# A change to a kernel

A Trainium2 kernel in Tile for eight cores. Each change is traced through the code before it is run; then its result is given, and at the end why.

## The inputs

From the reference program:

~~~python
D_MODEL = 2048
BATCH = 1
SEQ = 512
DEPTH = 2
N_REC = (DEPTH + 1) // 2
N_ATT = DEPTH // 2
RG_WIDTH = 2048
RG_HEADS = 8
RG_BLOCK = RG_WIDTH // RG_HEADS
CONV_WIDTH = 4
RG_C = 8.0
HG_HEADS = 16
HG_DK = 128
HG_DV = 128
HG_QK = HG_HEADS * HG_DK
HG_WIDTH = HG_HEADS * HG_DV
HG_CHUNK = 64
REC_IN = 2 * RG_WIDTH + 2 * HG_QK + 2 * HG_WIDTH
REC_OUT = RG_WIDTH + HG_WIDTH
REC_SPLITS = (RG_WIDTH, 2 * RG_WIDTH, 2 * RG_WIDTH + HG_QK,
              2 * RG_WIDTH + 2 * HG_QK, 2 * RG_WIDTH + 2 * HG_QK + HG_WIDTH)
ATT_HEADS = 8
ATT_DH = 128
ATT_QK = ATT_HEADS * 2 * ATT_DH
ATT_WIDTH = ATT_HEADS * 2 * ATT_DH
ATT_IN = 2 * ATT_QK + 2 * ATT_WIDTH
ATT_SPLITS = (ATT_QK, 2 * ATT_QK, 2 * ATT_QK + ATT_WIDTH)
ATT_BLOCK = 128
ROPE_DIM = ATT_DH // 4
ROPE_THETA = 500000.0
NORM_EPS = 1e-6
SUBLN_EPS = 1e-5
kernel_name = 'hybrid_rglru_hgrn2_diffattn'
_drawn_inputs = setup_float32
def setup_float32(seed: int = 0) -> dict:
    key = jax.random.key(0)
    ks = jax.random.split(key, 24)
    f32 = jnp.float32
    def nrm(k, shape, scale):
        return jax.random.normal(k, shape, f32) * scale
    u = jax.random.uniform(ks[10], (N_REC, RG_WIDTH), f32, 0.9, 0.999)
    a0 = u ** (1.0 / RG_C)
    rg_lambda = jnp.log(a0) - jnp.log1p(-a0)
    return {
        'x': nrm(ks[0], (BATCH, SEQ, D_MODEL), 1.0),
        'rec_norm': 1.0 + nrm(ks[1], (N_REC, D_MODEL), 0.01),
        'rec_w_in': nrm(ks[2], (N_REC, D_MODEL, REC_IN), D_MODEL ** -0.5),
        'rg_conv_w': nrm(ks[3], (N_REC, CONV_WIDTH, RG_WIDTH), CONV_WIDTH ** -0.5),
        'rg_conv_b': nrm(ks[4], (N_REC, RG_WIDTH), 0.01),
        'rg_w_gate_a': nrm(ks[5], (N_REC, RG_HEADS, RG_BLOCK, RG_BLOCK), RG_BLOCK ** -0.5),
        'rg_b_gate_a': nrm(ks[6], (N_REC, RG_WIDTH), 0.01),
        'rg_w_gate_x': nrm(ks[7], (N_REC, RG_HEADS, RG_BLOCK, RG_BLOCK), RG_BLOCK ** -0.5),
        'rg_b_gate_x': nrm(ks[8], (N_REC, RG_WIDTH), 0.01),
        'rg_lambda': rg_lambda,
        'hg_lb': nrm(ks[11], (N_REC, HG_QK), 0.5),
        'hg_out_norm': 1.0 + nrm(ks[12], (N_REC, HG_DV), 0.01),
        'rec_w_out': nrm(ks[13], (N_REC, REC_OUT, D_MODEL), REC_OUT ** -0.5),
        'att_norm': 1.0 + nrm(ks[14], (N_ATT, D_MODEL), 0.01),
        'att_w_in': nrm(ks[15], (N_ATT, D_MODEL, ATT_IN), D_MODEL ** -0.5),
        'att_q_norm': 1.0 + nrm(ks[16], (N_ATT, ATT_DH), 0.01),
        'att_k_norm': 1.0 + nrm(ks[17], (N_ATT, ATT_DH), 0.01),
        'att_lambda': nrm(ks[18], (N_ATT, 4, ATT_DH), 0.1),
        'att_sub_norm': 1.0 + nrm(ks[19], (N_ATT, 2 * ATT_DH), 0.01),
        'att_w_out': nrm(ks[20], (N_ATT, ATT_WIDTH, D_MODEL), ATT_WIDTH ** -0.5),
    }
def setup_float32(seed=0):
    import zlib
    import numpy as np
    out = dict(_drawn_inputs(seed))
    spreads = {}
    factors = {'rec_norm': 7.506,
     'rg_b_gate_a': 8.0,
     'rg_b_gate_x': 8.0,
     'hg_out_norm': 8.0,
     'att_norm': 8.0,
     'att_q_norm': 8.0,
     'att_k_norm': 8.0,
     'att_lambda': 2.699,
     'att_sub_norm': 8.0}
    for name, (base, spread) in spreads.items():
        noise = np.random.default_rng([zlib.crc32(name.encode()), seed]).standard_normal(out[name].shape)
        drawn = base * np.exp(spread * noise) if base else spread * noise
        out[name] = __import__('jax').numpy.asarray(drawn.astype(out[name].dtype))
    for name, factor in factors.items():
        out[name] = (out[name] * factor).astype(out[name].dtype)
    return out
def setup_inputs():
    return {k: jnp.asarray(v).astype(jnp.bfloat16) for k, v in setup_float32(0).items()}
~~~

## The kernel

This version passes the check below. Parts that the changes do not touch are left out, as marked.

~~~python
import math
import numpy as np
import concourse.bass as bass
from concourse import mybir
AF = mybir.ActivationFunctionType
OP = mybir.AluOpType
AX = mybir.AxisListType
BF = mybir.dt.bfloat16
F16 = mybir.dt.float16
F32 = mybir.dt.float32
U8 = mybir.dt.uint8
T = 512
D = 2048
GROUPS = [list(range(8))]
LAM_INIT = 0.8 - 0.6 * math.exp(-0.3)
HSCALE = 1.0 / 16.0
def input_shard_spec():
    ax = ("core_a", "core_b", "hbm")
    return {
        "rg_conv_w": (None, None, ax),
        "rg_conv_b": (None, ax),
        "rg_w_gate_a": (None, ax, None, None),
# ... lines 23 to 30 left out
def _level_masks():
# ... lines 32 to 39 left out
    for i, m in enumerate(ms):
        out[:, i, :, :] = np.tile(m.astype(np.uint8), (4, 1))[:, None, :]
    return out.reshape(128, 6 * 256)
def _rope_tables():
    half = 16
# ... lines 45 to 52 left out
def kernel(tc, ins, outs):
# ... lines 54 to 56 left out
    V, S, G, PE, SY = nc.vector, nc.scalar, nc.gpsimd, nc.tensor, nc.sync
    out = outs[0]
    x = ins["x"]
    ET = mybir.EngineType
# ... lines 61 to 67 left out
    pid = SY.partition_id()
    with contextlib.ExitStack() as es:
        cst = es.enter_context(tc.tile_pool(name="cst", bufs=1))
        wp = es.enter_context(tc.tile_pool(name="wp", bufs=1))
        psA = es.enter_context(tc.tile_pool(name="psA", bufs=4, space=bass.MemoryType.PSUM))
        psB = es.enter_context(tc.tile_pool(name="psB", bufs=4, space=bass.MemoryType.PSUM))
        l0 = es.enter_context(contextlib.ExitStack())
        w0 = l0.enter_context(tc.tile_pool(name="w0", bufs=1))
        def mm_ps():
            return psA.tile([128, 512], F32, name="mm", tag="mm")
        def aux_ps(dt=F32, n=512):
            return psB.tile([128, n], dt, name="aux", tag="aux")
        ident = cst.tile([128, 128], BF, name="ident")
        prow = cst.tile([48, 128], BF, name="prow")
        lamrow = cst.tile([2, 128], BF, name="lamrow")
        xt = [w0.tile([128, D], BF, name="xt", tag="s4", bufs=9) for _ in range(4)]
        w_in = ins["rec_w_in"]
        gw = {}
        def wload(name, gi, halves=1):
            w_t = wp.tile([128, 16, 256], BF, name=f"w_{name}", tag="w8", bufs=6)
            v = w_in[0, :, bass.ds(pid * 256 + gi * 2048, 256)].rearrange("(k p) c -> p k c", p=128)
            n = 16 // halves
            for i in range(halves):
                SY.dma_start(out=w_t[:, i * n:(i + 1) * n, :], in_=v[:, i * n:(i + 1) * n, :])
            gw[name] = w_t
        S.dma_start(out=ident[:], in_=c_eye[:, :])
        S.dma_start(out=prow[0:16, :], in_=ins["rec_norm"][0, :].rearrange("(k p) -> k p", p=128))
        S.dma_start(out=lamrow[:], in_=ins["rg_lambda"][0, :].rearrange("(m p) -> m p", p=128))
        for j in range(4):
            SY.dma_start(out=xt[j][:], in_=x[0, j * 128:(j + 1) * 128, :])
        wload("f", 3, halves=2)
        def vec_rows(r0, ap, n):
            SY.dma_start(out=prow[r0:r0 + n, :], in_=ap)
        vec_rows(16, ins["rg_conv_w"][0, :, :].rearrange("t (m p) -> (t m) p", p=128), 8)
        vec_rows(24, ins["rg_conv_b"][0, :].rearrange("(m p) -> m p", p=128), 2)
        vec_rows(26, ins["rg_b_gate_a"][0, :].rearrange("(m p) -> m p", p=128), 2)
        vec_rows(28, ins["rg_b_gate_x"][0, :].rearrange("(m p) -> m p", p=128), 2)
        vec_rows(30, ins["hg_out_norm"][0:1, :], 1)
        vec_rows(31, ins["att_norm"][0, :].rearrange("(m p) -> m p", p=128), 2)
        NR = 33
        wload("q", 2)
        lvlm = cst.tile([128, 6, 256], U8, name="lvlm")
        SY.dma_start(out=lvlm[:], in_=c_lvl[:, :].rearrange("p (a b) -> p a b", a=6))
        wload("x", 0)
        wga = cst.tile([128, 2, 256], BF, name="wga")
        wgx = cst.tile([128, 2, 256], BF, name="wgx")
        SY.dma_start(out=wga[:], in_=ins["rg_w_gate_a"][0, 0, :, :].rearrange("(k p) c -> p k c", p=128))
        SY.dma_start(out=wgx[:], in_=ins["rg_w_gate_x"][0, 0, :, :].rearrange("(k p) c -> p k c", p=128))
        wload("hg", 5)
        wload("rg", 1)
        wload("v", 4)
        xown = cst.tile([128, 4, 256], BF, name="xown")
        SY.dma_start(out=xown[:], in_=x[0, :, bass.ds(pid * 256, 256)].rearrange("(j p) c -> p j c", p=128))
        wo = wp.tile([128, 32, 256], BF, name="wo")
        SY.dma_start(out=wo[:, 0:16, :], in_=ins["rec_w_out"][0, 0:2048, :].rearrange("(k p) c -> p k c", p=128))
        SY.dma_start(out=wo[:, 16:32, :], in_=ins["rec_w_out"][0, 2048:4096, :].rearrange("(k p) c -> p k c", p=128))
        maskb_t = cst.tile([128, 128], BF, name="maskb_t")
        SY.dma_start(out=maskb_t[:], in_=c_maskb[:, :])
        rope = cst.tile([128, 4, 2, 32], F32, name="rope")
        SY.dma_start(out=rope[:], in_=c_rope[:, :].rearrange("p (a b c) -> p a b c", a=4, b=2))
        gqk = cst.tile([128, 2, 128], BF, name="gqk")
        for i, nm in enumerate(("att_q_norm", "att_k_norm")):
            SY.dma_start(out=gqk[:, i, :], in_=ins[nm][0, :].partition_broadcast(128))
        gsub = cst.tile([128, 256], BF, name="gsub")
        SY.dma_start(out=gsub[:], in_=ins["att_sub_norm"][0, :].partition_broadcast(128))
        alam = cst.tile([128, 4, 128], BF, name="alam")
        SY.dma_start(out=alam[:], in_=ins["att_lambda"][0, :, :].rearrange("a b -> (a b)").partition_broadcast(128).rearrange("p (a b) -> p a b", a=4))
        awo = wp.tile([128, 16, 256], BF, name="awo")
        SY.dma_start(out=awo[:], in_=ins["att_w_out"][0, :, :].rearrange("(k p) c -> p k c", p=128))
        w_at = ins["att_w_in"]
        ones_bf = cst.tile([128, 128], BF, name="ones_bf")
        V.memset(ones_bf[:], 1.0)
        wz = cst.tile([128, 512], BF, name="wz")
        V.memset(wz[:], 0.0)
        nhalf = cst.tile([128, 4], F32, name="nhalf")
        G.memset(nhalf[:], -0.5)
        def const_col(v, name):
            t_ = cst.tile([128, 1], F32, name=name)
            V.memset(t_[:], v)
            return t_
# ... lines 148 to 151 left out
        for _ in range(12):
            wps = mm_ps()
            PE.matmul(wps[:], lhsT=wz[:, 0:128], rhs=wz[:], start=True, stop=True)
        splr = cst.tile([2, 128], BF, name="splr")
        S.activation(splr[:], lamrow[:], AF.Softplus, scale=-1.0)
        p_ps = aux_ps(BF, 128)
        PE.transpose(p_ps[:, 0:16], prow[0:16, :], ident[0:16, 0:16])
        PE.transpose(p_ps[:, 16:18], splr[:], ident[0:2, 0:2])
        grec = cst.tile([128, 16], F32, name="grec")
        V.tensor_copy(grec[:], p_ps[:, 0:16])
        sp4 = cst.tile([128, 2], F32, name="sp4")
        V.tensor_scalar(sp4[:], p_ps[:, 16:18], 4.0, None, OP.mult)
        sp4n = cst.tile([128, 2], F32, name="sp4n")
        V.tensor_scalar(sp4n[:], p_ps[:, 16:18], -4.0, None, OP.mult)
        hTq = [wp.tile([128, 8, 512], F16, name=f"hT{i}", tag="h8", bufs=2) for i in range(2)]
        hT = [hTq[k // 8][:, k % 8, :] for k in range(16)]
        ss = cst.tile([128, 4, 2], F32, name="ss")
        rstd = cst.tile([128, 4], F32, name="rstd")
        sq1 = w0.tile([128, 1024], BF, name="sq1")
        sq2 = w0.tile([128, 1024], BF, name="sq2")
        diags = []
        for j in range(4):
            S.activation(sq1[:], xt[j][:, 0:1024], AF.Square, accum_out=ss[:, j, 0:1])
            V.scalar_tensor_tensor(sq2[:], xt[j][:, 1024:2048], 1.0, xt[j][:, 1024:2048], OP.mult, OP.mult, accum_out=ss[:, j, 1:2])
            ms = cst.tile([128, 1], F32, name=f"ms{j}")
            V.tensor_tensor(ms[:], ss[:, j, 0:1], ss[:, j, 1:2], OP.add)
            V.tensor_scalar(ms[:], ms[:], 1.0 / D, 1e-6, OP.mult, OP.add)
            G.tensor_tensor(rstd[:, j:j + 1], ms[:], nhalf[:, 0:1], OP.pow)
            dg = cst.tile([128, 128], F16, name=f"dg{j}")
            V.tensor_scalar(dg[:], ident[:], rstd[:, j:j + 1], None, OP.mult)
            diags.append(dg)
        Sall = w0.tile([128, 2, 2688], F16, name="Sall")
        G.memset(Sall[:], 0.0)
        for hf in range(2):
            for kb in range(8):
                tp = aux_ps()
                for q in range(2):
                    k = kb * 2 + q
                    for jj in range(2):
                        j = hf * 2 + jj
                        PE.matmul(tp[:, q * 256 + jj * 128:q * 256 + jj * 128 + 128], lhsT=xt[j][:, k * 128:(k + 1) * 128], rhs=diags[j][:], start=True, stop=True)
                for q in range(2):
                    k = kb * 2 + q
                    dst = hT[k][:, hf * 256:hf * 256 + 256]
                    if q == 0:
                        V.tensor_scalar(dst, tp[:, 0:256], grec[:, k:k + 1], None, OP.mult)
                    else:
                        S.activation(dst, tp[:, 256:512], AF.Copy, scale=grec[:, k:k + 1])
        def proj_cm(name, m, mid=None):
            ps = mm_ps()
            for k in range(16):
                if k == 8 and mid is not None:
                    mid()
                PE.matmul(ps[:], lhsT=gw[name][:, k, m * 128:(m + 1) * 128], rhs=hT[k][:], start=(k == 0), stop=(k == 15))
            return ps
        def big(name, dt=F32):
            return w0.tile([128, 1024], dt, name=name, tag="s4", bufs=9)
        def half(m):
            return slice(m * 512, (m + 1) * 512)
        Tt = big("Tt")
        KG = big("KG")
        for m in range(2):
            ps = proj_cm("f", m)
            S.activation(KG[:, half(m)], ps[:], AF.Sigmoid, scale=-1.0)
            S.activation(Tt[:, half(m)], ps[:], AF.Sigmoid)
        p_ps2 = aux_ps(BF, 128)
        PE.transpose(p_ps2[:, 0:NR], prow[0:NR, :], ident[0:NR, 0:NR])
        pc = cst.tile([128, NR], F32, name="pc")
        V.tensor_copy(pc[:], p_ps2[:, 0:NR])
        cw = lambda tap, m: pc[:, 16 + tap * 2 + m:17 + tap * 2 + m]
        cb = lambda m: pc[:, 24 + m:25 + m]
        hb = cst.tile([128, 4], F32, name="hb")
        V.tensor_scalar(hb[:], pc[:, 26:30], 0.5, None, OP.mult)
        gatt = cst.tile([128, 2], F32, name="gatt")
        V.tensor_scalar(gatt[:], pc[:, 31:33], HSCALE, None, OP.mult)
        qs = big("qs")
        QF = big("QF")
        qb = w0.tile([128, 1024], BF, name="qb", tag="mx", bufs=3)
        kb_ = w0.tile([128, 1024], BF, name="kb_", tag="mx", bufs=3)
        for m in range(2):
            ps = proj_cm("q", m)
            S.activation(qs[:, half(m)], ps[:], AF.Silu)
            V.tensor_tensor(QF[:, half(m)], qs[:, half(m)], Tt[:, half(m)], OP.mult)
            V.tensor_copy(kb_[:, half(m)], KG[:, half(m)])
            V.tensor_copy(qb[:, half(m)], qs[:, half(m)])
        acc = w0.tile([128, 256], F16, name="acc")
        Sv = Sall[:, :, 0:2560].rearrange("p h (i c) -> p h i c", c=640)
        Sv1 = Sall[:, :, 128:2688].rearrange("p h (i c) -> p h i c", c=1280)
        def small_level(idx, kt, qt):
# ... lines 241 to 250 left out
        def level_prep(h):
            n = 1024 // (2 * h)
            mx = w0.tile([128, 1024], BF, name="mxl", tag="mx", bufs=3)
# ... lines 254 to 258 left out
            if h < 256:
# ... lines 260 to 263 left out
                Tn = w0.tile([128, 512], F32, name="Tn", tag="Tn", bufs=2)
# ... lines 265 to 298 left out
        pend = []
        hs = [1, 2, 4, 8, 16, 32, 64, 128, 256]
        def level_step():
            if pend:
                level_mm(*pend.pop())
            if hs:
                h = hs.pop(0)
                pend.append((h, level_prep(h)))
        xc = [w0.tile([128, 512], F16, name=f"xc{m}") for m in range(2)]
        def conv(m, ps):
            cacc = w0.tile([128, 512], F32, name="cacc", tag="cacc", bufs=2)
            V.tensor_scalar(cacc[:], ps[:], cw(3, m), cb(m), OP.mult, OP.add)
            for sft in (1, 2):
                V.scalar_tensor_tensor(cacc[:, sft:], ps[:, 0:512 - sft], cw(3 - sft, m), cacc[:, sft:], OP.mult, OP.add)
            V.tensor_copy(xc[m][:, 0:3], cacc[:, 0:3])
            V.scalar_tensor_tensor(xc[m][:, 3:], ps[:, 0:509], cw(0, m), cacc[:, 3:], OP.mult, OP.add)
        def first_levels():
            level_step()
            small_level(0, kb_, qb)
        ps = proj_cm("x", 0, mid=first_levels)
        conv(0, ps)
        ps = proj_cm("x", 1, mid=level_step)
        conv(1, ps)
        level_step()
        sgh = [w0.tile([128, 512], F16, name=f"sgh{m}") for m in range(2)]
        for m in range(2):
            ps = proj_cm("hg", m, mid=level_step)
            S.activation(sgh[m][:], ps[:], AF.Silu)
            level_step()
        thr = big("thr")
        ix = big("ix")
        wt = big("wt")
        def gates(m):
            ps = mm_ps()
            for k in range(2):
                PE.matmul(ps[:], lhsT=wga[:, k, m * 128:(m + 1) * 128], rhs=xc[k][:], start=(k == 0), stop=(k == 1))
            S.activation(thr[:, half(m)], ps[:], AF.Tanh, scale=0.5, bias=hb[:, m:m + 1])
            ps = mm_ps()
            for k in range(2):
                PE.matmul(ps[:], lhsT=wgx[:, k, m * 128:(m + 1) * 128], rhs=xc[k][:], start=(k == 0), stop=(k == 1))
            S.activation(ix[:, half(m)], ps[:], AF.Tanh, scale=0.5, bias=hb[:, 2 + m:3 + m])
            S.activation(wt[:, half(m)], thr[:, half(m)], AF.Tanh, scale=sp4[:, m:m + 1], bias=sp4[:, m:m + 1])
            V.scalar_tensor_tensor(ix[:, half(m)], ix[:, half(m)], 1.0, xc[m][:], OP.add, OP.mult)
        gates(0)
        sgr = [w0.tile([128, 512], F16, name=f"sgr{m}") for m in range(2)]
        for m in range(2):
            ps = proj_cm("rg", m, mid=level_step)
            S.activation(sgr[m][:], ps[:], AF.Silu)
            if m == 0:
                gates(1)
            level_step()
        while pend or hs:
            level_step()
        for g in range(4):
            src = acc[32 * g:32 * g + 32, :].rearrange("p (h i c) -> p h i c", h=2, i=4)
            dst = Sv[32 * g:32 * g + 32, :, :, 32 * g:32 * g + 32]
            V.tensor_copy(dst, src)
        yall = [wp.tile([128, 8, 512], F16, name=f"yall{i}", tag="w8", bufs=6) for i in range(4)]
        class Coll:
            def __init__(self, dsts, **kw):
                self.st = contextlib.ExitStack()
                self.cc = self.st.enter_context(tc.collective(replica_groups=GROUPS, shared_outs=list(dsts), sems=len(dsts), **kw))
                self.dsts = list(dsts)
                self.i = 0
            def send(self, src, pat="R p f -> S p R f"):
                d, s = self.dsts[self.i], self.cc.sems[self.i]
                inc = self.cc.remote_dma_broadcast_einops(d, src, remote_sem=s, repeat=pat)
                self.cc.wait_inc(s, inc, acquire=[d])
                self.i += 1
            def close(self):
                self.st.close()
        YO = (2, 0, 3, 1)
        cy = Coll([yall[i][:] for i in YO])
        aw = {}
        def awload(name, gi):
            w_t = wp.tile([128, 16, 256], BF, name=f"aw_{name}", tag="w8", bufs=6)
            SY.dma_start(out=w_t[:], in_=w_at[0, :, bass.ds(pid * 256 + gi * 2048, 256)].rearrange("(k p) c -> p k c", p=128))
            aw[name] = w_t
        awload("q", 0)
        S.preload_act_table_set("natural_log_exp_and_others")
        ya = [w0.tile([128, 512], F16, name=f"ya{m}") for m in range(2)]
        yb = [w0.tile([128, 512], F16, name=f"yb{m}") for m in range(2)]
        def recur(m):
            l1 = w0.tile([128, 512], F32, name="l1", tag="rgt", bufs=4)
            l2 = w0.tile([128, 512], F32, name="l2", tag="rgt", bufs=4)
            a_ = w0.tile([128, 512], F32, name="a_", tag="rgt", bufs=4)
            h_ = w0.tile([128, 512], F32, name="h_", tag="rgt", bufs=4)
            S.activation(l1[:], wt[:, half(m)], AF.Ln, scale=0.5, bias=c_tiny[:])
            S.activation(l2[:], wt[:, half(m)], AF.Ln, scale=1.0, bias=c_one[:])
            V.tensor_tensor(l1[:], l1[:], l2[:], OP.subtract)
            S.activation(a_[:], thr[:, half(m)], AF.Exp, scale=sp4n[:, m:m + 1], bias=sp4n[:, m:m + 1])
            S.activation(l1[:], l1[:], AF.Exp, scale=0.5)
            V.tensor_tensor(l1[:], l1[:], ix[:, half(m)], OP.mult)
            V.tensor_tensor_scan(h_[:], a_[:], l1[:], 0.0, OP.mult, OP.add)
            V.tensor_tensor(ya[m][:], h_[:], sgr[m][:], OP.mult)
            cy.send(ya[m][:])
        vt = w0.tile([128, 2, 512], F16, name="vt")
        def vproj(hd):
            ps = mm_ps()
            for j in range(4):
                for k in range(16):
                    PE.matmul(ps[:, j * 128:j * 128 + 128], lhsT=hT[k][:, j * 128:(j + 1) * 128], rhs=gw["v"][:, k, hd * 128:(hd + 1) * 128], start=(k == 0), stop=(k == 15))
            S.activation(vt[:, hd, :], ps[:], AF.Copy)
        ops = [None, None]
        def av(hd):
            o_ps = mm_ps()
            for i in range(4):
                PE.matmul(o_ps[:, i * 128:512], lhsT=vt[:, hd, i * 128:(i + 1) * 128], rhs=Sall[:, hd, i * 640:i * 512 + 512], start=(i == 0), stop=(i == 3))
            ops[hd] = o_ps
        def hgout(hd):
            o_ps = ops[hd]
            osq = w0.tile([128, 512], BF, name="osq", tag="osq", bufs=2)
            S.activation(osq[:], o_ps[:], AF.Square)
            ssp = aux_ps()
            PE.matmul(ssp[:], lhsT=ones_bf[:], rhs=osq[:], start=True, stop=True)
            rs = w0.tile([128, 512], F32, name="hrs", tag="hrs", bufs=2)
            S.activation(rs[:], ssp[:], AF.Ln, scale=1.0 / 128, bias=c_hgeps[:])
            S.activation(rs[:], rs[:], AF.Exp, scale=-0.5)
            V.tensor_tensor(rs[:], rs[:], sgh[hd][:], OP.mult)
            V.scalar_tensor_tensor(yb[hd][:], o_ps[:], pc[:, 30:31], rs[:], OP.mult, OP.mult)
            cy.send(yb[hd][:])
        recur(0)
        vproj(0)
        av(0)
        hgout(0)
        recur(1)
        vproj(1)
        awload("k", 1)
        av(1)
        hgout(1)
        xp = [mm_ps() for _ in range(2)]
        for m in range(2):
            for j in range(4):
                PE.matmul(xp[m][:, j * 128:(j + 1) * 128], lhsT=xown[:, j, m * 128:(m + 1) * 128], rhs=ident[:], start=(j == 0), stop=False, skip_group_check=True)
        def oproj(pi, m, stop=False):
            for r in range(8):
                k = (16 if pi < 2 else 0) + 2 * r + (pi % 2)
                PE.matmul(xp[m][:], lhsT=wo[:, k, m * 128:(m + 1) * 128], rhs=yall[pi][:, r, :], start=False, stop=(stop and r == 7), skip_group_check=True)
        h1u = [cst.tile([128, 512], F16, name=f"h1u{m}") for m in range(2)]
        x1f = [cst.tile([128, 512], F32, name=f"x1f{m}") for m in range(2)]
        x1q = [cst.tile([128, 512], BF, name=f"x1q{m}") for m in range(2)]
        ssp1 = aux_ps()
        ssl = cst.tile([1, 512], F32, name="ssl")
        h1a = [wp.tile([128, 8, 512], F16, name=f"h1a{i}", tag="h8", bufs=2) for i in range(2)]
        ss8 = cst.tile([8, 512], F32, name="ss8")
        def x1_post(m):
            S.activation(h1u[m][:], xp[m][:], AF.Copy, scale=gatt[:, m:m + 1])
            ch.send(h1u[m][:])
            V.tensor_copy(x1f[m][:], xp[m][:])
            S.activation(x1q[m][:], xp[m][:], AF.Square)
        oproj(YO[0], 0)
        oproj(YO[0], 1)
        oproj(YO[1], 0)
        oproj(YO[1], 1)
        oproj(YO[2], 0)
        oproj(YO[3], 0, stop=True)
        cy.close()
        ch = Coll([h1a[0][:], h1a[1][:], ss8[:]])
        x1_post(0)
        oproj(YO[2], 1)
        oproj(YO[3], 1, stop=True)
        x1_post(1)
        for m in range(2):
            PE.matmul(ssp1[0:1, :], lhsT=ones_bf[:, 0:1], rhs=x1q[m][:], start=(m == 0), stop=(m == 1))
        S.activation(ssl[:], ssp1[0:1, :], AF.Copy)
        ch.send(ssl[:], "R p f -> S (R p) f")
        ch.close()
        l0.close()
        w1 = es.enter_context(tc.tile_pool(name="w1", bufs=1))
        awload("v", 2)
        awload("g", 3)
        x1tok = w1.tile([128, 4, 256], F32, name="x1tok")
        identf = w1.tile([128, 128], F32, name="identf")
        V.tensor_copy(identf[:], ident[:])
        for jp in range(2):
            ps = aux_ps()
            for jj in range(2):
                for m in range(2):
                    j = jp * 2 + jj
                    PE.transpose(ps[:, jj * 256 + m * 128:jj * 256 + m * 128 + 128], x1f[m][:, j * 128:(j + 1) * 128], identf[:])
            S.activation(x1tok[:, jp * 2:jp * 2 + 2, :], ps[:].rearrange("p (a b) -> p a b", a=2), AF.Copy)
        nlam = w1.tile([128, 1], F32, name="nlam")
        lprod = w1.tile([128, 2, 128], F32, name="lprod")
        lsum = w1.tile([128, 2], F32, name="lsum")
# ... lines 483 to 488 left out
        gsl = w1.tile([128, 256], F32, name="gsl")
        V.tensor_scalar(gsl[:], gsub[:], 1.0 - LAM_INIT, None, OP.mult)
        ones8 = w1.tile([8, 1], F32, name="ones8")
        V.memset(ones8[:], 1.0)
        qk_ps = [mm_ps() for _ in range(4)]
        def qkproj(i, j):
            for r in range(8):
                k = 2 * r + i
                lh = h1a[i][:, r, j * 128:(j + 1) * 128]
                first, last = (i == 0 and r == 0), (i == 1 and r == 7)
                PE.matmul(qk_ps[j][:, 0:256], lhsT=lh, rhs=aw["q"][:, k, :], start=first, stop=last, skip_group_check=True)
                PE.matmul(qk_ps[j][:, 256:512], lhsT=lh, rhs=aw["k"][:, k, :], start=False, stop=last, skip_group_check=True)
        ms1 = w1.tile([128, 4], F32, name="ms1")
        epsq = w1.tile([128, 4], F32, name="epsq")
        rs16 = w1.tile([128, 4], F32, name="rs16")
        hrs = w1.tile([128, 4], F32, name="hrs1")
        def stats():
            st_ps = aux_ps(F32, 4)
            for j in range(4):
                PE.matmul(st_ps[:, j:j + 1], lhsT=ss8[:, j * 128:(j + 1) * 128], rhs=ones8[:], start=True, stop=True)
            V.tensor_scalar(ms1[:], st_ps[:, 0:4], 1.0 / D, 1e-6, OP.mult, OP.add)
            V.tensor_scalar(epsq[:], ms1[:], 1e-6 * HSCALE * HSCALE, None, OP.mult)
            S.activation(rs16[:], ms1[:], AF.Ln)
            S.activation(rs16[:], rs16[:], AF.Exp, scale=-0.5)
            V.tensor_scalar(rs16[:], rs16[:], 1.0 / HSCALE, None, OP.mult)
            V.tensor_scalar(hrs[:], rs16[:], 0.5, None, OP.mult)
        qkT = w1.tile([128, 4, 512], F16, name="qkT")
# ... lines 516 to 518 left out
        def qk_norm(j):
            sqv = w1.tile([128, 512], F32, name="sqv", tag="sqv", bufs=2)
            S.activation(sqv[:], qk_ps[j][:], AF.Square)
            r4 = w1.tile([128, 4], F32, name="r4", tag="r4", bufs=2)
            V.reduce_sum(r4[:], sqv[:].rearrange("p (a b) -> p a b", a=4), axis=AX.X)
            V.tensor_scalar(r4[:], r4[:], 1.0 / 128, epsq[:, j:j + 1], OP.mult, OP.add)
            S.activation(r4[:], r4[:], AF.Ln)
            S.activation(r4[:], r4[:], AF.Exp, scale=-0.5)
            qn = w1.tile([128, 4, 128], F16, name="qn", tag="qn", bufs=2)
            for i in range(4):
                V.scalar_tensor_tensor(qn[:, i, :], qk_ps[j][:, i * 128:(i + 1) * 128], r4[:, i:i + 1], gqk[:, i // 2, :], OP.mult, OP.mult)
            rA = w1.tile([128, 4, 32], F32, name="rA", tag="rA", bufs=2)
            rB = w1.tile([128, 4, 32], F32, name="rB", tag="rB", bufs=2)
            ccb = rope[:, j, 0:1, :].to_broadcast([128, 4, 32])
            V.tensor_tensor(rA[:], qn[:, :, 0:32], ccb, OP.mult)
            V.tensor_tensor(rB[:, :, 0:16], qn[:, :, 16:32], rope[:, j, 1:2, 0:16].to_broadcast([128, 4, 16]), OP.mult)
            V.tensor_tensor(rB[:, :, 16:32], qn[:, :, 0:16], rope[:, j, 1:2, 16:32].to_broadcast([128, 4, 16]), OP.mult)
            V.tensor_tensor(qn[:, :, 0:32], rA[:], rB[:], OP.add)
            qnt[j] = qn
        def qk_T(j):
            tp = aux_ps(F16, 512)
            for i in range(4):
                PE.transpose(tp[:, i * 128:(i + 1) * 128], qnt[j][:, i, :], identh[:])
            S.activation(qkT[:, :, j * 128:(j + 1) * 128], tp[:].rearrange("p (a b) -> p a b", a=4), AF.Copy)
        identh = w1.tile([128, 128], F16, name="identh")
        V.tensor_copy(identh[:], ident[:])
        att = {}
        def scores(j):
            n = (j + 1) * 128
            pr, lr = [], []
            for i in range(2):
                sc = aux_ps()
                PE.matmul(sc[:, 0:n], lhsT=qkT[:, i, j * 128:(j + 1) * 128], rhs=qkT[:, 2 + i, 0:n], start=True, stop=False)
                PE.matmul(sc[:, j * 128:n], lhsT=ident[:], rhs=maskb_t[:], start=False, stop=True)
                nm = w1.tile([128, 1], F32, name="nm", tag="nm", bufs=4)
                V.reduce_max(nm[:], sc[:, 0:n], axis=AX.X)
                V.tensor_scalar(nm[:], nm[:], -qscale, None, OP.mult)
                p_ = w1.tile([128, 512], F16, name="p_", tag="p_", bufs=4)
                l_ = w1.tile([128, 1], F32, name="l_", tag="l_", bufs=4)
                S.activation(p_[:, 0:n], sc[:, 0:n], AF.Exp, scale=qscale, bias=nm[:], accum_out=l_[:])
                V.reciprocal(l_[:], l_[:])
                pr.append(p_)
                lr.append(l_)
            V.tensor_tensor(lr[1][:], lr[1][:], nlam[:], OP.mult)
            V.tensor_scalar(pr[0][:, 0:n], pr[0][:, 0:n], lr[0][:], None, OP.mult)
            at = w1.tile([128, 512], F16, name="at", tag="at", bufs=2)
            V.scalar_tensor_tensor(at[:, 0:n], pr[1][:, 0:n], lr[1][:], pr[0][:, 0:n], OP.mult, OP.add)
            att[j] = at
        def at_T(j):
            n = (j + 1) * 128
            tp = aux_ps(F16, 512)
            for kb in range(j + 1):
                PE.transpose(tp[:, kb * 128:(kb + 1) * 128], att[j][:, kb * 128:(kb + 1) * 128], identh[:])
            aT = w1.tile([128, 512], F16, name=f"aT{j}")
            S.activation(aT[:, 0:n], tp[:, 0:n], AF.Copy)
            attnT[j] = aT
        va = w1.tile([128, 4, 256], F16, name="va")
        Gt = w1.tile([128, 4, 256], F16, name="Gt")
        pvg = {}
        def hproj(name, j):
            if j % 2 == 0:
                pvg[name] = mm_ps()
            ps = pvg[name][:, (j % 2) * 256:(j % 2) * 256 + 256]
            for k2 in range(16):
                i, r = k2 // 8, k2 % 8
                PE.matmul(ps, lhsT=h1a[i][:, r, j * 128:(j + 1) * 128], rhs=aw[name][:, 2 * r + i, :], start=(k2 == 0), stop=(k2 == 15))
            return ps
        def vj(j):
            ps = hproj("v", j)
            S.activation(va[:, j, :], ps, AF.Copy, scale=rs16[:, j:j + 1])
        def gj(j):
            ps = hproj("g", j)
            gx = w1.tile([128, 256], F32, name="gx", tag="gx", bufs=2)
            th = w1.tile([128, 256], F32, name="th", tag="th", bufs=2)
            S.activation(th[:], ps, AF.Tanh, scale=hrs[:, j:j + 1])
            V.scalar_tensor_tensor(gx[:], ps, hrs[:, j:j + 1], gsl[:], OP.mult, OP.mult)
            V.scalar_tensor_tensor(Gt[:, j, :], th[:], 1.0, gx[:], OP.add, OP.mult)
        y1a = [wp.tile([128, 2, 8, 256], F16, name=f"y1a{i}", tag="w8", bufs=6) for i in range(2)]
        yy = {}
        def pv(j):
            o_ps = aux_ps(F32, 256)
            for kb in range(j + 1):
                PE.matmul(o_ps[:, 0:256], lhsT=attnT[j][:, kb * 128:(kb + 1) * 128], rhs=va[:, kb, :], start=(kb == 0), stop=(kb == j))
            osq = w1.tile([128, 256], F32, name="osq1", tag="osq1", bufs=2)
            so = w1.tile([128, 1], F32, name="so", tag="so", bufs=2)
            S.activation(osq[:], o_ps[:, 0:256], AF.Square, accum_out=so[:])
            V.tensor_scalar(so[:], so[:], 1.0 / 256, 1e-5, OP.mult, OP.add)
            ro = w1.tile([128, 1], F32, name="ro", tag="ro", bufs=2)
            G.tensor_tensor(ro[:], so[:], nhalf[:, 0:1], OP.pow)
            y_ = w1.tile([128, 256], F16, name="y_", tag="y_", bufs=2)
            V.scalar_tensor_tensor(y_[:], o_ps[:, 0:256], ro[:], Gt[:, j, :], OP.mult, OP.mult)
            yy[j] = y_
        def y_T(j):
            tp = aux_ps(F16, 256)
            for m in range(2):
                PE.transpose(tp[:, m * 128:(m + 1) * 128], yy[j][:, m * 128:(m + 1) * 128], identh[:])
            yT = w1.tile([128, 256], F16, name="yT", tag="yT", bufs=4)
            V.tensor_copy(yT[:], tp[:, 0:256])
            cf.send(yT[:])
        def final(j):
            ps = mm_ps()
            for k in range(16):
                r, m = k // 2, k % 2
                PE.matmul(ps[:, 0:256], lhsT=y1a[j // 2][:, j % 2, r, m * 128:(m + 1) * 128], rhs=awo[:, k, :], start=(k == 0), stop=(k == 15))
            fo = w1.tile([128, 256], BF, name="fo", tag="fo", bufs=4)
            V.tensor_tensor(fo[:], ps[:, 0:256], x1tok[:, j, :], OP.add)
            return fo
        for j in range(4):
            qkproj(0, j)
        stats()
        qkproj(1, 0)
        qk_norm(0)
        qkproj(1, 1)
        qk_norm(1)
        qkproj(1, 2)
        qk_T(0)
        qk_norm(2)
        scores(0)
        qkproj(1, 3)
        vj(0)
        at_T(0)
        qk_T(1)
        qk_norm(3)
        scores(1)
        vj(1)
        at_T(1)
        qk_T(2)
        scores(2)
        vj(2)
        S.preload_act_table_set("exp_and_others")
        vj(3)
        fin = [wp.tile([128, 2, 8, 256], BF, name=f"fin{i}", tag="w8", bufs=6) for i in range(2)]
        cf = Coll([y1a[j // 2][:, j % 2] for j in range(4)] + [fin[j // 2][:, j % 2] for j in range(4)])
        at_T(2)
        qk_T(3)
        gj(0)
        pv(0)
        scores(3)
        gj(1)
        y_T(0)
        pv(1)
        gj(2)
        y_T(1)
        pv(2)
        at_T(3)
        gj(3)
        y_T(2)
        pv(3)
        f0 = final(0)
        y_T(3)
        cf.send(f0[:])
        for j in range(1, 4):
            f_ = final(j)
            cf.send(f_[:])
        cf.close()
        for j in range(4):
            SY.dma_start(out=out[0, j * 128:(j + 1) * 128, :], in_=fin[j // 2][:, j % 2].rearrange("p r c -> p (r c)"))
~~~

## The check

Each version is built for the chip and then run in the instruction-level simulator with its race detector on. The run must end, and the outputs must be finite and agree with the reference within bounds. A version can fail by a data race, a semaphore race, a deadlock, NaN or inf, wrong values, a read of memory that it has not written, or a refusal by the build. The simulator fills memory that was never written with NaN and refuses most reads of bytes that still belong to an earlier tile. Tile gives a tile its slot at its first write; tiles of one tag take their slots in the order in which the code first writes them, while other ready work may be reordered; a deadlock over slots is found when the kernel is built.

## Change 1, to the kernel above

~~~diff
--- before.py
+++ after.py
@@ -92,10 +92,15 @@
             gw[name] = w_t
         S.dma_start(out=ident[:], in_=c_eye[:, :])
         S.dma_start(out=prow[0:16, :], in_=ins["rec_norm"][0, :].rearrange("(k p) -> k p", p=128))
-        S.dma_start(out=lamrow[:], in_=ins["rg_lambda"][0, :].rearrange("(m p) -> m p", p=128))
-        for j in range(4):
-            SY.dma_start(out=xt[j][:], in_=x[0, j * 128:(j + 1) * 128, :])
-        wload("f", 3, halves=2)
+        SY.dma_start(out=xt[0][:], in_=x[0, 0:128, :])
+        SY.dma_start(out=xt[1][:], in_=x[0, 128:256, :])
+        gw["f"] = wp.tile([128, 16, 256], BF, name="w_f", tag="w8", bufs=6)
+        wf_v = w_in[0, :, bass.ds(pid * 256 + 3 * 2048, 256)].rearrange("(k p) c -> p k c", p=128)
+        SY.dma_start(out=gw["f"][:, 0:8, :], in_=wf_v[:, 0:8, :])
+        SY.dma_start(out=xt[2][:], in_=x[0, 256:384, :])
+        SY.dma_start(out=xt[3][:], in_=x[0, 384:512, :])
+        SY.dma_start(out=gw["f"][:, 8:16, :], in_=wf_v[:, 8:16, :])
+        SY.dma_start(out=lamrow[:], in_=ins["rg_lambda"][0, :].rearrange("(m p) -> m p", p=128))
         def vec_rows(r0, ap, n):
             SY.dma_start(out=prow[r0:r0 + n, :], in_=ap)
         vec_rows(16, ins["rg_conv_w"][0, :, :].rearrange("t (m p) -> (t m) p", p=128), 8)
@@ -113,8 +118,8 @@
         wgx = cst.tile([128, 2, 256], BF, name="wgx")
         SY.dma_start(out=wga[:], in_=ins["rg_w_gate_a"][0, 0, :, :].rearrange("(k p) c -> p k c", p=128))
         SY.dma_start(out=wgx[:], in_=ins["rg_w_gate_x"][0, 0, :, :].rearrange("(k p) c -> p k c", p=128))
+        wload("rg", 1)
         wload("hg", 5)
-        wload("rg", 1)
         wload("v", 4)
         xown = cst.tile([128, 4, 256], BF, name="xown")
         SY.dma_start(out=xown[:], in_=x[0, :, bass.ds(pid * 256, 256)].rearrange("(j p) c -> p j c", p=128))
@@ -149,20 +154,13 @@
         c_one = const_col(1.0, "c_one")
         c_hgeps = const_col(128e-6, "c_hgeps")
         es.enter_context(tc.manual_schedule(engines={ET.PE, ET.Activation, ET.Pool}))
-        for _ in range(12):
+        for _ in range(20):
             wps = mm_ps()
             PE.matmul(wps[:], lhsT=wz[:, 0:128], rhs=wz[:], start=True, stop=True)
-        splr = cst.tile([2, 128], BF, name="splr")
-        S.activation(splr[:], lamrow[:], AF.Softplus, scale=-1.0)
         p_ps = aux_ps(BF, 128)
         PE.transpose(p_ps[:, 0:16], prow[0:16, :], ident[0:16, 0:16])
-        PE.transpose(p_ps[:, 16:18], splr[:], ident[0:2, 0:2])
         grec = cst.tile([128, 16], F32, name="grec")
         V.tensor_copy(grec[:], p_ps[:, 0:16])
-        sp4 = cst.tile([128, 2], F32, name="sp4")
-        V.tensor_scalar(sp4[:], p_ps[:, 16:18], 4.0, None, OP.mult)
-        sp4n = cst.tile([128, 2], F32, name="sp4n")
-        V.tensor_scalar(sp4n[:], p_ps[:, 16:18], -4.0, None, OP.mult)
         hTq = [wp.tile([128, 8, 512], F16, name=f"hT{i}", tag="h8", bufs=2) for i in range(2)]
         hT = [hTq[k // 8][:, k % 8, :] for k in range(16)]
         ss = cst.tile([128, 4, 2], F32, name="ss")
@@ -170,7 +168,7 @@
         sq1 = w0.tile([128, 1024], BF, name="sq1")
         sq2 = w0.tile([128, 1024], BF, name="sq2")
         diags = []
-        for j in range(4):
+        def xstat(j):
             S.activation(sq1[:], xt[j][:, 0:1024], AF.Square, accum_out=ss[:, j, 0:1])
             V.scalar_tensor_tensor(sq2[:], xt[j][:, 1024:2048], 1.0, xt[j][:, 1024:2048], OP.mult, OP.mult, accum_out=ss[:, j, 1:2])
             ms = cst.tile([128, 1], F32, name=f"ms{j}")
@@ -180,23 +178,19 @@
             dg = cst.tile([128, 128], F16, name=f"dg{j}")
             V.tensor_scalar(dg[:], ident[:], rstd[:, j:j + 1], None, OP.mult)
             diags.append(dg)
-        Sall = w0.tile([128, 2, 2688], F16, name="Sall")
-        G.memset(Sall[:], 0.0)
-        for hf in range(2):
-            for kb in range(8):
-                tp = aux_ps()
+        def xtr(hf, kb):
+            tp = aux_ps()
+            for q in range(2):
+                k = kb * 2 + q
+                for jj in range(2):
+                    j = hf * 2 + jj
+                    PE.matmul(tp[:, q * 256 + jj * 128:q * 256 + jj * 128 + 128], lhsT=xt[j][:, k * 128:(k + 1) * 128], rhs=diags[j][:], start=True, stop=True)
+            k = kb * 2
+            if kb % 2 == 0:
+                V.tensor_tensor(hTq[k // 8][:, k % 8:k % 8 + 2, hf * 256:hf * 256 + 256], tp[:].rearrange("p (q t) -> p q t", q=2), grec[:, k:k + 2].unsqueeze(2).to_broadcast([128, 2, 256]), OP.mult)
+            else:
                 for q in range(2):
-                    k = kb * 2 + q
-                    for jj in range(2):
-                        j = hf * 2 + jj
-                        PE.matmul(tp[:, q * 256 + jj * 128:q * 256 + jj * 128 + 128], lhsT=xt[j][:, k * 128:(k + 1) * 128], rhs=diags[j][:], start=True, stop=True)
-                for q in range(2):
-                    k = kb * 2 + q
-                    dst = hT[k][:, hf * 256:hf * 256 + 256]
-                    if q == 0:
-                        V.tensor_scalar(dst, tp[:, 0:256], grec[:, k:k + 1], None, OP.mult)
-                    else:
-                        S.activation(dst, tp[:, 256:512], AF.Copy, scale=grec[:, k:k + 1])
+                    S.activation(hT[k + q][:, hf * 256:hf * 256 + 256], tp[:, q * 256:q * 256 + 256], AF.Copy, scale=grec[:, k + q:k + q + 1])
         def proj_cm(name, m, mid=None):
             ps = mm_ps()
             for k in range(16):
@@ -208,12 +202,34 @@
             return w0.tile([128, 1024], dt, name=name, tag="s4", bufs=9)
         def half(m):
             return slice(m * 512, (m + 1) * 512)
+        f_ps = [mm_ps() for _ in range(2)]
+        def fproj(hf, k0, k1):
+            tsl = slice(hf * 256, hf * 256 + 256)
+            for m in range(2):
+                for k in range(k0, k1):
+                    PE.matmul(f_ps[m][:, tsl], lhsT=gw["f"][:, k, m * 128:(m + 1) * 128], rhs=hT[k][:, tsl], start=(k == 0), stop=(k == 15))
+        xstat(0)
+        xstat(1)
+        for kb in range(4):
+            xtr(0, kb)
+        xstat(2)
+        for kb in range(4, 8):
+            xtr(0, kb)
+        xstat(3)
+        Sall = w0.tile([128, 2, 2688], F16, name="Sall")
+        G.memset(Sall[:], 0.0)
+        fproj(0, 0, 8)
+        for kb in range(8):
+            xtr(1, kb)
+        fproj(0, 8, 16)
+        fproj(1, 0, 16)
         Tt = big("Tt")
         KG = big("KG")
         for m in range(2):
-            ps = proj_cm("f", m)
-            S.activation(KG[:, half(m)], ps[:], AF.Sigmoid, scale=-1.0)
-            S.activation(Tt[:, half(m)], ps[:], AF.Sigmoid)
+            S.activation(KG[:, half(m)], f_ps[m][:], AF.Sigmoid, scale=-1.0)
+            S.activation(Tt[:, half(m)], f_ps[m][:], AF.Sigmoid)
+        splr = cst.tile([2, 128], BF, name="splr")
+        S.activation(splr[:], lamrow[:], AF.Softplus, scale=-1.0)
         p_ps2 = aux_ps(BF, 128)
         PE.transpose(p_ps2[:, 0:NR], prow[0:NR, :], ident[0:NR, 0:NR])
         pc = cst.tile([128, NR], F32, name="pc")
@@ -224,12 +240,19 @@
         V.tensor_scalar(hb[:], pc[:, 26:30], 0.5, None, OP.mult)
         gatt = cst.tile([128, 2], F32, name="gatt")
         V.tensor_scalar(gatt[:], pc[:, 31:33], HSCALE, None, OP.mult)
+        sp4 = cst.tile([128, 2], F32, name="sp4")
+        sp4n = cst.tile([128, 2], F32, name="sp4n")
         qs = big("qs")
         QF = big("QF")
         qb = w0.tile([128, 1024], BF, name="qb", tag="mx", bufs=3)
         kb_ = w0.tile([128, 1024], BF, name="kb_", tag="mx", bufs=3)
         for m in range(2):
             ps = proj_cm("q", m)
+            if m == 0:
+                p_ps3 = aux_ps(BF, 128)
+                PE.transpose(p_ps3[:, 0:2], splr[:], ident[0:2, 0:2])
+                V.tensor_scalar(sp4[:], p_ps3[:, 0:2], 4.0, None, OP.mult)
+                V.tensor_scalar(sp4n[:], p_ps3[:, 0:2], -4.0, None, OP.mult)
             S.activation(qs[:, half(m)], ps[:], AF.Silu)
             V.tensor_tensor(QF[:, half(m)], qs[:, half(m)], Tt[:, half(m)], OP.mult)
             V.tensor_copy(kb_[:, half(m)], KG[:, half(m)])
@@ -320,11 +343,6 @@
         ps = proj_cm("x", 1, mid=level_step)
         conv(1, ps)
         level_step()
-        sgh = [w0.tile([128, 512], F16, name=f"sgh{m}") for m in range(2)]
-        for m in range(2):
-            ps = proj_cm("hg", m, mid=level_step)
-            S.activation(sgh[m][:], ps[:], AF.Silu)
-            level_step()
         thr = big("thr")
         ix = big("ix")
         wt = big("wt")
@@ -339,20 +357,6 @@
             S.activation(ix[:, half(m)], ps[:], AF.Tanh, scale=0.5, bias=hb[:, 2 + m:3 + m])
             S.activation(wt[:, half(m)], thr[:, half(m)], AF.Tanh, scale=sp4[:, m:m + 1], bias=sp4[:, m:m + 1])
             V.scalar_tensor_tensor(ix[:, half(m)], ix[:, half(m)], 1.0, xc[m][:], OP.add, OP.mult)
-        gates(0)
-        sgr = [w0.tile([128, 512], F16, name=f"sgr{m}") for m in range(2)]
-        for m in range(2):
-            ps = proj_cm("rg", m, mid=level_step)
-            S.activation(sgr[m][:], ps[:], AF.Silu)
-            if m == 0:
-                gates(1)
-            level_step()
-        while pend or hs:
-            level_step()
-        for g in range(4):
-            src = acc[32 * g:32 * g + 32, :].rearrange("p (h i c) -> p h i c", h=2, i=4)
-            dst = Sv[32 * g:32 * g + 32, :, :, 32 * g:32 * g + 32]
-            V.tensor_copy(dst, src)
         yall = [wp.tile([128, 8, 512], F16, name=f"yall{i}", tag="w8", bufs=6) for i in range(4)]
         class Coll:
             def __init__(self, dsts, **kw):
@@ -367,15 +371,15 @@
                 self.i += 1
             def close(self):
                 self.st.close()
-        YO = (2, 0, 3, 1)
+        YO = (2, 3, 0, 1)
         cy = Coll([yall[i][:] for i in YO])
         aw = {}
         def awload(name, gi):
             w_t = wp.tile([128, 16, 256], BF, name=f"aw_{name}", tag="w8", bufs=6)
-            SY.dma_start(out=w_t[:], in_=w_at[0, :, bass.ds(pid * 256 + gi * 2048, 256)].rearrange("(k p) c -> p k c", p=128))
+            src = w_at[0, :, bass.ds(pid * 256 + gi * 2048, 256)].rearrange("(k p) c -> p k c", p=128)
+            for i in range(4):
+                SY.dma_start(out=w_t[:, 4 * i:4 * i + 4, :], in_=src[:, 4 * i:4 * i + 4, :])
             aw[name] = w_t
-        awload("q", 0)
-        S.preload_act_table_set("natural_log_exp_and_others")
         ya = [w0.tile([128, 512], F16, name=f"ya{m}") for m in range(2)]
         yb = [w0.tile([128, 512], F16, name=f"yb{m}") for m in range(2)]
         def recur(m):
@@ -392,13 +396,47 @@
             V.tensor_tensor_scan(h_[:], a_[:], l1[:], 0.0, OP.mult, OP.add)
             V.tensor_tensor(ya[m][:], h_[:], sgr[m][:], OP.mult)
             cy.send(ya[m][:])
+        sgr = [w0.tile([128, 512], F16, name=f"sgr{m}") for m in range(2)]
+        sgh = [w0.tile([128, 512], F16, name=f"sgh{m}") for m in range(2)]
+        ps = proj_cm("rg", 0, mid=level_step)
+        S.activation(sgr[0][:], ps[:], AF.Silu)
+        level_step()
+        gates(0)
+        def mid_rg():
+            level_step()
+            gates(1)
+        ps = proj_cm("rg", 1, mid=mid_rg)
+        S.activation(sgr[1][:], ps[:], AF.Silu)
+        S.preload_act_table_set("natural_log_exp_and_others")
+        level_step()
+        def mid_hg():
+            level_step()
+            recur(0)
+        hps0 = proj_cm("hg", 0, mid=mid_hg)
+        level_step()
+        recur(1)
+        hps1 = proj_cm("hg", 1, mid=level_step)
+        S.activation(sgh[0][:], hps0[:], AF.Silu)
+        S.activation(sgh[1][:], hps1[:], AF.Silu)
+        S.preload_act_table_set("natural_log_exp_and_others")
+        while pend or hs:
+            level_step()
+        for g in range(4):
+            src = acc[32 * g:32 * g + 32, :].rearrange("p (h i c) -> p h i c", h=2, i=4)
+            dst = Sv[32 * g:32 * g + 32, :, :, 32 * g:32 * g + 32]
+            V.tensor_copy(dst, src)
+        awload("q", 0)
         vt = w0.tile([128, 2, 512], F16, name="vt")
-        def vproj(hd):
-            ps = mm_ps()
-            for j in range(4):
+        vps = {}
+        def vproj(hd, j0, j1):
+            if hd not in vps:
+                vps[hd] = mm_ps()
+            ps = vps[hd]
+            for j in range(j0, j1):
                 for k in range(16):
                     PE.matmul(ps[:, j * 128:j * 128 + 128], lhsT=hT[k][:, j * 128:(j + 1) * 128], rhs=gw["v"][:, k, hd * 128:(hd + 1) * 128], start=(k == 0), stop=(k == 15))
-            S.activation(vt[:, hd, :], ps[:], AF.Copy)
+            if j1 == 4:
+                V.tensor_copy(vt[:, hd, :], ps[:])
         ops = [None, None]
         def av(hd):
             o_ps = mm_ps()
@@ -417,15 +455,13 @@
             V.tensor_tensor(rs[:], rs[:], sgh[hd][:], OP.mult)
             V.scalar_tensor_tensor(yb[hd][:], o_ps[:], pc[:, 30:31], rs[:], OP.mult, OP.mult)
             cy.send(yb[hd][:])
-        recur(0)
-        vproj(0)
+        vproj(0, 0, 4)
+        vproj(1, 0, 1)
         av(0)
+        vproj(1, 1, 3)
         hgout(0)
-        recur(1)
-        vproj(1)
+        vproj(1, 3, 4)
         awload("k", 1)
-        av(1)
-        hgout(1)
         xp = [mm_ps() for _ in range(2)]
         for m in range(2):
             for j in range(4):
@@ -446,23 +482,20 @@
             ch.send(h1u[m][:])
             V.tensor_copy(x1f[m][:], xp[m][:])
             S.activation(x1q[m][:], xp[m][:], AF.Square)
+        av(1)
         oproj(YO[0], 0)
+        hgout(1)
+        oproj(YO[1], 0)
         oproj(YO[0], 1)
-        oproj(YO[1], 0)
-        oproj(YO[1], 1)
         oproj(YO[2], 0)
         oproj(YO[3], 0, stop=True)
         cy.close()
         ch = Coll([h1a[0][:], h1a[1][:], ss8[:]])
         x1_post(0)
+        oproj(YO[1], 1)
         oproj(YO[2], 1)
         oproj(YO[3], 1, stop=True)
         x1_post(1)
-        for m in range(2):
-            PE.matmul(ssp1[0:1, :], lhsT=ones_bf[:, 0:1], rhs=x1q[m][:], start=(m == 0), stop=(m == 1))
-        S.activation(ssl[:], ssp1[0:1, :], AF.Copy)
-        ch.send(ssl[:], "R p f -> S (R p) f")
-        ch.close()
         l0.close()
         w1 = es.enter_context(tc.tile_pool(name="w1", bufs=1))
         awload("v", 2)
@@ -470,13 +503,12 @@
         x1tok = w1.tile([128, 4, 256], F32, name="x1tok")
         identf = w1.tile([128, 128], F32, name="identf")
         V.tensor_copy(identf[:], ident[:])
-        for jp in range(2):
+        def tok_T(m):
             ps = aux_ps()
-            for jj in range(2):
-                for m in range(2):
-                    j = jp * 2 + jj
-                    PE.transpose(ps[:, jj * 256 + m * 128:jj * 256 + m * 128 + 128], x1f[m][:, j * 128:(j + 1) * 128], identf[:])
-            S.activation(x1tok[:, jp * 2:jp * 2 + 2, :], ps[:].rearrange("p (a b) -> p a b", a=2), AF.Copy)
+            for j in range(4):
+                PE.transpose(ps[:, j * 128:j * 128 + 128], x1f[m][:, j * 128:(j + 1) * 128], identf[:])
+            S.activation(x1tok[:, :, m * 128:(m + 1) * 128], ps[:].rearrange("p (a b) -> p a b", a=4), AF.Copy)
+        tok_T(0)
         nlam = w1.tile([128, 1], F32, name="nlam")
         lprod = w1.tile([128, 2, 128], F32, name="lprod")
         lsum = w1.tile([128, 2], F32, name="lsum")
@@ -490,8 +522,10 @@
         V.tensor_scalar(gsl[:], gsub[:], 1.0 - LAM_INIT, None, OP.mult)
         ones8 = w1.tile([8, 1], F32, name="ones8")
         V.memset(ones8[:], 1.0)
-        qk_ps = [mm_ps() for _ in range(4)]
+        qk_ps = {}
         def qkproj(i, j):
+            if i == 0:
+                qk_ps[j] = mm_ps()
             for r in range(8):
                 k = 2 * r + i
                 lh = h1a[i][:, r, j * 128:(j + 1) * 128]
@@ -576,9 +610,7 @@
         Gt = w1.tile([128, 4, 256], F16, name="Gt")
         pvg = {}
         def hproj(name, j):
-            if j % 2 == 0:
-                pvg[name] = mm_ps()
-            ps = pvg[name][:, (j % 2) * 256:(j % 2) * 256 + 256]
+            ps = mm_ps()[:, 0:256]
             for k2 in range(16):
                 i, r = k2 // 8, k2 % 8
                 PE.matmul(ps, lhsT=h1a[i][:, r, j * 128:(j + 1) * 128], rhs=aw[name][:, 2 * r + i, :], start=(k2 == 0), stop=(k2 == 15))
@@ -623,38 +655,46 @@
             fo = w1.tile([128, 256], BF, name="fo", tag="fo", bufs=4)
             V.tensor_tensor(fo[:], ps[:, 0:256], x1tok[:, j, :], OP.add)
             return fo
-        for j in range(4):
-            qkproj(0, j)
+        qkproj(0, 0)
+        for m in range(2):
+            PE.matmul(ssp1[0:1, :], lhsT=ones_bf[:, 0:1], rhs=x1q[m][:], start=(m == 0), stop=(m == 1))
+        S.activation(ssl[:], ssp1[0:1, :], AF.Copy)
+        ch.send(ssl[:], "R p f -> S (R p) f")
+        ch.close()
+        tok_T(1)
+        qkproj(0, 1)
+        qkproj(0, 2)
+        qkproj(1, 0)
         stats()
-        qkproj(1, 0)
         qk_norm(0)
         qkproj(1, 1)
         qk_norm(1)
         qkproj(1, 2)
         qk_T(0)
         qk_norm(2)
+        qkproj(0, 3)
         scores(0)
         qkproj(1, 3)
+        qk_T(1)
+        qk_norm(3)
         vj(0)
         at_T(0)
-        qk_T(1)
-        qk_norm(3)
         scores(1)
         vj(1)
+        qk_T(2)
+        vj(2)
         at_T(1)
-        qk_T(2)
         scores(2)
-        vj(2)
+        vj(3)
+        qk_T(3)
+        pv(0)
+        gj(0)
         S.preload_act_table_set("exp_and_others")
-        vj(3)
+        scores(3)
+        at_T(2)
+        gj(1)
         fin = [wp.tile([128, 2, 8, 256], BF, name=f"fin{i}", tag="w8", bufs=6) for i in range(2)]
         cf = Coll([y1a[j // 2][:, j % 2] for j in range(4)] + [fin[j // 2][:, j % 2] for j in range(4)])
-        at_T(2)
-        qk_T(3)
-        gj(0)
-        pv(0)
-        scores(3)
-        gj(1)
         y_T(0)
         pv(1)
         gj(2)
@@ -664,12 +704,12 @@
         gj(3)
         y_T(2)
         pv(3)
-        f0 = final(0)
+        fo = [final(0), None, None, None]
         y_T(3)
-        cf.send(f0[:])
+        cf.send(fo[0][:])
         for j in range(1, 4):
-            f_ = final(j)
-            cf.send(f_[:])
+            fo[j] = final(j)
+            cf.send(fo[j][:])
         cf.close()
         for j in range(4):
             SY.dma_start(out=out[0, j * 128:(j + 1) * 128, :], in_=fin[j // 2][:, j % 2].rearrange("p r c -> p (r c)"))
~~~

### Trace

1. Hunks in order.
- Loads: `xt` and `w_f` interleaved on SY; `lamrow` moves to SY; `rg` loads before `hg` (tag w8).
- Warm-up 12 to 20 matmuls (tag mm); `splr`, `sp4`, `sp4n` move later.
- Norm split into `xstat`/`xtr`; evacuation is one two-row V op or two S ops; `Sall` memset later.
- `f_ps` holds two mm banks, filled by `fproj` in column halves; `p_ps3` takes one aux bank.
- `sgh`, `gates`, `recur` and the level drain are reordered; `YO` becomes (2, 3, 0, 1); `awload` makes four DMAs.
- `vproj` takes j ranges and V evacuates it; `av`, `hgout`, `oproj` are reordered.
- The `ssp1` and `ssl` send and `ch.close()` move behind `qkproj(0, 0)`; `tok_T(m)` replaces the jp loop.
- `qk_ps` becomes a dict; `hproj` takes a fresh mm tile per call.
- Attention tail reordered; `fo` becomes a list.

2. Loads. `wf_v[:, 0:8, :]` and `wf_v[:, 8:16, :]` cover k = 0..15; x rows 0..511 are covered in four pieces. `lamrow` is loaded before its Softplus. Every byte of `w_f` has a writer.

3. `xtr`: with kb = 0, k = 0 and the destination is `hTq[0][:, 0:2, 0:256]`; with kb = 4, k = 8 gives `hTq[1][:, 0:2, ...]`; kb = 7 is odd, so S writes hT[14] and hT[15]. Even kb gives k%8 of 0 or 4, so k%8+2 stays within 8. Input shapes are [128, 2, 256] from PSUM and a broadcast of `grec[:, k:k + 2]` from SBUF: one PSUM input. `diags[0..1]` exist before hf 0, `diags[2..3]` before `xtr(1, ...)`. All 16 hT rows are written in both halves before `proj_cm("q", 0)`.

4. Does `fproj` lose a partial sum? Bank f_ps[0]: `fproj(0, 0, 8)` starts columns 0:256 at k = 0, `fproj(0, 8, 16)` finishes them, and only then `fproj(1, 0, 16)` starts columns 256:512. The Trainium skill (PSUM) states that a starting matmul clears has_written over the whole bank × quadrants but no data. The first half is finished by then, so its data stays. f_ps[1] follows the same sequence in another bank. The intervening `xtr(1, kb)` calls write aux tiles.

5. `sp4`: Softplus writes `splr`, then `p_ps3[:, 0:2]` is transposed on PE and V writes `sp4` and `sp4n` in the q loop at m = 0. `gates(0)` comes afterwards. The bf16 transpose has two columns, an even count.

6. w8 slots, six. First writes: f, q, x, rg, hg, v. Then yall[2] (recur(0)), yall[3] (recur(1)), aw_q, yall[0] (hgout(0)), aw_k, yall[1] (hgout(1)). The f slot is free after `fproj`, q after its projections, x after conv's projections, rg and hg after theirs, v after `vproj(1, 3, 4)`, which precedes `hgout(1)`. No wait goes backward. aw_v and aw_g take slots that `oproj` frees; y1a and fin need four more, available from yall[0], yall[1], aw_q and aw_k, the last two read lastly by `qkproj(1, 3)`, ahead of `fin`.

7. YO against data: sends are ya[0], ya[1], yb[0], yb[1] into yall[2], yall[3], yall[0], yall[1]. `oproj` takes k = 2r + pi%2 for pi ≥ 2 and 16 + 2r + pi%2 for pi < 2, so ya[1] meets pi = 3 and yb[0] meets pi = 0. The rows match.

8. `recur(0)` in `mid_hg` reads thr, wt and ix half 0 (`gates(0)`) and sgr[0]; all come earlier. `recur(1)` reads what `gates(1)` and the `rg` 1 Silu wrote. `sgh` is written before `hgout`. The level drain and acc copies still precede `av(0)`. The bodies of `level_prep` and `level_mm` are left out in part, so their PSUM tags are not judged.

9. mm banks, four. hg: hps0 and hps1 are live together. Then vps[0], vps[1], ops[0], xp[0] fill four; xp[1] follows vps[0], freed by its V copy. `av(1)` needs another, which vps[1] or ops[0] gives, both having readers that wait for nothing later. oproj(·, 1) comes before x1_post(1) with `stop` on YO[3], and each xp[m] receives all four YO entries: m = 1 gets 0, then 1, 2, 3. Complete.

10. Later mm tiles: qk_ps[0], [1], [2] are held, `qkproj(0, 3)` takes the fourth, `vj(0)` takes the bank that `qk_norm(0)` released. The order closes without a cycle. `ssp1` reads x1q in cst, which outlives `l0.close()`; `ssl` is sent into `ss8` before `stats()`; `tok_T(0)` reads x1f[0], `tok_T(1)` x1f[1], and the pair covers x1tok's 256 columns.

11. Attention tail, readers against writers. scores(0) needs qk_T(0): present. at_T(0) precedes scores(1); scores(3) follows qk_T(3); at_T(2) follows scores(2); vj(0..3) all precede pv(0). The new lines read `qk_T(3)`, `pv(0)`, `gj(0)`. Before the change, `gj(0)` stood ahead of `pv(0)`.

12. Who writes `Gt[:, 0, :]` before `pv(0)`? `Gt = w1.tile([128, 4, 256], F16, name="Gt")` is only a declaration. The sole writer is in gj: `V.scalar_tensor_tensor(Gt[:, j, :], th[:], 1.0, gx[:], OP.add, OP.mult)`. With j = 0 it is traced after `pv(0)`, whose last compute line is `V.scalar_tensor_tensor(y_[:], o_ps[:, 0:256], ro[:], Gt[:, j, :], OP.mult, OP.mult)`. Calls so far were vj(0..3), which write `va`, not `Gt`. No gj(j) of any j has run, so the tile has had no write at all. Could scheduling move the write forward? The dependency follows program order: the read comes first and the write is a write-after-read behind it. So the read meets memory never written through `Gt`.

13. The others: gj(1) precedes pv(1), gj(2) precedes pv(2), gj(3) precedes pv(3). Only j = 0 is inverted. The result y_ would go through y_T(0) and `cf.send` into every core's y1a and final(0), but the read itself comes first.

14. Weighing: slots, accumulation groups and send order close on the printed lines. The inverted pair `pv(0)`, `gj(0)` is certain on every schedule. The forecast is that the check stops at the read of `Gt[:, 0, :]`, unwritten; a lesser possibility is that the missing slot surfaces as a refusal or a stall in the build, or as NaN downstream.

Verdict before the run: it reads memory that it has not written, or goes out of bounds (chance of passing: 3 in 100).

### Result

The version deadlocked.

~~~text
concourse.bass_interp.DeadlockException: Deadlock detected!
Tile yall0_679 (needed by I-684, InstRemoteDMABroadcastHostgenTriggerAnt from kernel.py::364) is waiting for a slot of tag 'w8' of pool 'wp' (bufs=6); only 5 of that tag's slots are held (by w_hg_146, w_rg_144, w_v_148, yall2_681, yall3_682).
Tile Tn_792 (needed by I-793, InstTensorTensor from kernel.py::288) is waiting for a slot of tag 'Tn' (without tag= or offset=, a tile's tag is its name) of pool 'w0' (bufs=2); all of that tag's slots are held by Tn_674, Tn_742.
If the tiles on a line above must be live at the same time, raise bufs= for their tag or give some of them another tag.
Core 0, ins I-685, InstRegisterAlu from kernel.py::364 deadlocked waiting for instruction I-684, InstRemoteDMABroadcastHostgenTriggerAnt from kernel.py::364 to start in instruction I-685
Core 0, ins I-741, InstTensorTensor from kernel.py::286 deadlocked waiting for instruction I-685, InstRegisterAlu from kernel.py::364 to start in instruction I-741
Core 0, ins I-789, InstActivation from kernel.py::281 deadlocked waiting for instruction I-741, InstTensorTensor from kernel.py::286 to complete in instruction I-789
Core 0, ins I-791, InstTensorTensor from kernel.py::286 deadlocked waiting for instruction I-741, InstTensorTensor from kernel.py::286 to complete in instruction I-791
Core 0, ins I-791, InstTensorTensor from kernel.py::286 deadlocked waiting for instruction I-789, InstActivation from kernel.py::281 to complete in instruction I-791
Core 0, ins I-797, InstActivation from kernel.py::353 deadlocked waiting for instruction I-789, InstActivation from kernel.py::281 to start in instruction I-797
Core 0, ins I-801, InstActivation from kernel.py::357 deadlocked waiting for instruction I-797, InstActivation from kernel.py::353 to start in instruction I-801
Core 0, ins I-802, InstActivation from kernel.py::358 deadlocked waiting for instruction I-797, InstActivation from kernel.py::353 to complete in instruction I-802
[cut]
~~~

## Trying a fix

I-684, from line 364, is the `tc.collective` call in `Coll.__init__`, so opening `cy` needs all four `yall` tiles, not one per send as step 6 assumed. The change left that call before the `rg` and `hg` projections. Only w_f, w_q and w_x, three of six w8 slots, can be free; w_rg, w_hg and w_v hold three. yall2 and yall3 got slots; yall0 and yall1 cannot both follow. I-685 and I-741 wait behind I-684; line 353 in `gates` and tile Tn_792 follow, so the projections that would free w_rg never run. The message is cut. Four slots are needed before `recur(0)` sends: opening after `proj_cm("rg", 1)` supplies the fourth without another buffer. `cf` already opens late enough. Separately, step 12's `pv(0)` before `gj(0)` is mended.

~~~diff
--- before.py
+++ after.py
@@ -373,5 +373,4 @@
                 self.st.close()
         YO = (2, 3, 0, 1)
-        cy = Coll([yall[i][:] for i in YO])
         aw = {}
         def awload(name, gi):
@@ -410,4 +409,5 @@
         S.preload_act_table_set("natural_log_exp_and_others")
         level_step()
+        cy = Coll([yall[i][:] for i in YO])
         def mid_hg():
             level_step()
@@ -688,6 +688,6 @@
         vj(3)
         qk_T(3)
+        gj(0)
         pv(0)
-        gj(0)
         S.preload_act_table_set("exp_and_others")
         scores(3)
~~~

At the new opening w_f, w_q, w_x and w_rg have had their last reads, which gives four slots for four `yall` tiles; `hg` then frees one for aw_q and `v` one for aw_k. `Gt[:, 0, :]` now has its writer first. The risks are a fault hidden behind the deadlock in the reordered tail, the left-out level code, or pool `w0` closing while `ch` is open. Passing is likelier than not. Chance of passing: 72 in 100.

The patched version passed the check.

The run confirms the later opening: with it the build gets past the deadlock and the check passes, though the patched version was not run on a chip. What is given up is the collective's opening ahead of the `rg` projections; `recur(0)` and `recur(1)` still run among the `hg` projections. The swap of `gj(0)` and `pv(0)` was not tested alone. That the projections freeing `w_rg` never run is more than the message shows: it lists `w_rg` as held, so its last read had not finished, but the first `rg` projection may have run. The waits at lines 281, 286 and 288 lie in left-out code and the message is cut, so the link from `gates` back to the second `rg` projection is inferred.

## Why change 1 failed

A tile named in `shared_outs` needs its slot when the collective opens, not at its `cy.send`. The rule comes from the deadlock message read beside the printed `Coll.__init__`, and the run agrees. Before the change both the `rg` and the `hg` projections stood above the opening, so only `v` and the four `yall` tiles claimed w8 slots: 5 of 6.

On a chip. The build stops while the instructions are being ordered, so no program exists and nothing reaches a chip.

The trace in hindsight. Step 6 went wrong. It listed "yall[2] (recur(0)), yall[3] (recur(1)), aw_q, yall[0] (hgout(0))", giving each destination its slot at its send. Counting the w8 tiles that still had readers below the opening gives 3 + 4 = 7 against 6. Step 1 recorded the reordering but not that the opening now came first, and step 8 checked only that data is written before it is read.

Step 12 found a separate inversion: `pv(0)` reads `Gt[:, 0, :]` before `gj(0)` writes it. The code supports this, but the build stopped earlier, so its effect was not seen. The patched version swaps the two calls and does not have it.

Step 14 ranked that inversion first and gave a refusal or a stall in the build only as another way for it to surface, which was false. Its statement that the slots close on the printed lines was false too, as was "No wait goes backward" in step 6: the opening waits for a slot that only a projection below it releases.

To carry over. When a change moves work across the opening of a collective, count every SBUF tile in `shared_outs` as placed at that opening, add the same-tag tiles first written above it whose last accesses, reads or writes, are written below it, and compare with `bufs=`. An excess deadlocks when the readers that would free the missing slots wait for the opening, directly or through an engine's order.
